# A change to a kernel

A Trainium2 kernel in raw Bass. Each change is traced through the code before it is run; then its result is given, and at the end why.

## The inputs

From the reference program:

~~~python
D_MODEL = 2048
BATCH = 1
SEQ = 256
DEPTH = 1
POOL_WINDOWS = (2, 4, 8, 16)
POOL_GROUPS = 4
POOL_WIDTH = D_MODEL // 2
POOL_GROUP_DIM = POOL_WIDTH // POOL_GROUPS
GLA_HEADS = 4
GLA_KEY_DIM = D_MODEL // 2
GLA_VALUE_DIM = D_MODEL
GLA_HEAD_K = GLA_KEY_DIM // GLA_HEADS
GLA_HEAD_V = GLA_VALUE_DIM // GLA_HEADS
GLA_GATE_RANK = 16
GLA_GATE_TAU = 16.0
GLA_CHUNK = 64
D_FF = -(-8 * D_MODEL // (3 * 256)) * 256
N_BRANCHES = 2
EPS = 1e-6
IN_SIZES = (POOL_WIDTH, GLA_KEY_DIM, GLA_KEY_DIM, GLA_VALUE_DIM, GLA_GATE_RANK, GLA_VALUE_DIM, N_BRANCHES * D_MODEL)
D_IN = sum(IN_SIZES)
DEPTH_2 = 2
MEM_TOKENS = 256
ROPE_THETA = 10000.0
Q_BLOCK = 128
MLA_HEADS = D_MODEL // 256
QK_NOPE_DIM = 128
QK_ROPE_DIM = 64
QK_HEAD_DIM = QK_NOPE_DIM + QK_ROPE_DIM
V_HEAD_DIM = 128
Q_LORA_RANK = D_MODEL // 4
KV_LORA_RANK = D_MODEL // 8
MLA_WIDTH = MLA_HEADS * V_HEAD_DIM
CONV_WIDTH = D_MODEL // 4
CONV_K = 3
MEM_HEADS = 4
MEM_HEAD_DIM = D_MODEL // 16
def setup_inputs(seed=0):
    out = dict(first_inputs(seed))
    for name, value in second_inputs(seed + 1).items():
        if name != "x":
            out[name + "_2"] = value
    return out
def setup_inputs(seed=0):
    import zlib
    import numpy as np
    out = dict(_drawn_inputs(seed))
    spreads = {}
    factors = {'b_branch_gates': 8.0,
     'q_norm_g_2': 8.0,
     'kv_norm_g_2': 8.0,
     'mem_norm_g_2': 8.0,
     'post_norm_g_2': 3.627}
    for name, (base, spread) in spreads.items():
        noise = np.random.default_rng([zlib.crc32(name.encode()), seed]).standard_normal(out[name].shape)
        drawn = base * np.exp(spread * noise) if base else spread * noise
        out[name] = __import__('jax').numpy.asarray(drawn.astype(out[name].dtype))
    for name, factor in factors.items():
        out[name] = (out[name] * factor).astype(out[name].dtype)
    return out
~~~

## The kernel

This version passes the check below. Parts that the changes do not touch are left out, as marked.

~~~python
from contextlib import ExitStack
import numpy as np
import concourse.bass as bass
from concourse import mybir
F32 = mybir.dt.float32
F32R = mybir.dt.float32r
I32 = mybir.dt.int32
ACT = mybir.ActivationFunctionType
ALU = mybir.AluOpType
AX = mybir.AxisListType
T = 256
DM = 2048
KD = DM // 128
# ... lines 14 to 19 stand in the diff
C_END = C_INV + 32
GAINS = {}
_at = 0
for _n, _w in (("mix_pre", 16), ("ffn_pre", 16), ("pre0", 16), ("pre1", 16), ("mem0", 16), ("mem1", 16),
               ("q0", 4), ("q1", 4), ("kv0", 2), ("kv1", 2), ("gla", 4), ("pool", 8), ("conv0", 12), ("conv1", 12)):
    GAINS[_n] = (_at, _w)
    _at += _w
G_END = _at
def shape_constants():
    c = np.zeros((128, C_END), np.float32)
    c[:, C_ID:C_ID + 128] = np.eye(128, dtype=np.float32)
    for l, m in enumerate(LEVELS):
# ... lines 32 to 45 left out
    for g, w in enumerate((2, 4, 8, 16)):
# ... lines 47 to 52 left out
class Queues:
# ... lines 54 to 64 left out
    def put(self, engine, stage, fn, waits, by=1):
        sem = self.sem(stage)
        need = {}
        for w in waits:
            if w is not None:
                need[w[0]] = max(need.get(w[0], 0), w[1])
        for name, value in need.items():
            if self.waited[engine].get(name, 0) < value:
                self.waited[engine][name] = value
                self.engines[engine].wait_ge(self.sems[name], value)
        self.count[stage] += by
        fn(self.engines[engine]).then_inc(sem, by)
        return stage, self.count[stage]
    def pe(self, fn, *waits, stage="pe_bg"):
        return self.put("tensor", stage, fn, waits)
    def dve(self, fn, *waits, stage="dve_bg"):
        return self.put("vector", stage, fn, waits)
    def act(self, fn, *waits, stage="act_bg"):
        return self.put("scalar", stage, fn, waits)
    def pool(self, fn, *waits, stage="pool"):
        return self.put("gpsimd", stage, fn, waits)
    def dma(self, stage, out, in_, *waits):
        return self.put("sync", stage, lambda e: e.dma_start(out, in_), waits, by=16)
class Halves:
    def __init__(self, h, l):
        self.h, self.l, self.ready, self.read = h, l, {}, None
class Group:
    def __init__(self, act, cols, kts, per, fin, gain=None):
        self.act, self.cols, self.kts, self.per, self.fin, self.gain = act, cols, kts, per, fin, gain
# ... lines 94 to 99 stand in the diff
def build(nc, a, cst, cpool, gains, out):
    with ExitStack() as ctx:
        q = Queues(nc, ctx)
        base = 1152
        def at(name, shape, off, dt=F32):
            return nc.alloc_sbuf_tensor_at(name, shape, dt, offset=base + int(off * 1024))
        ident = at("ident", [128, 128], 0)
        gain = at("gain", [128, G_END], 0.5)
        st = at("st", [128, 256], 1.5)
        junk = at("junk", [128, 512], 2.5)
# ... lines 110 to 113 left out
        wh = [at(f"wh{i}", [128, 1024], 36 + 4 * i, F32R) for i in range(NSPLIT)]
        wl = [at(f"wl{i}", [128, 1024], 52 + 4 * i, F32R) for i in range(NSPLIT)]
        RA, RB, RC = 68, 100, 132
        def halves(name, nk, off_h, off_l):
            return Halves(at(name + "h", [128, nk, T], off_h, F32R), at(name + "l", [128, nk, T], off_l, F32R))
        pm = [ctx.enter_context(nc.psum_tensor(f"pm{i}", [128, 2, 512], F32)) for i in range(2)]
        pb = {i: ctx.enter_context(nc.psum_tensor(f"pb{i}", [128, 512], F32)) for i in (4, 5, 6, 7)}
        pm_free = [(), ()]
        bank_free = {4: (), 5: (), 6: (), 7: ()}
        busy = set()
        done = {}
        def acquire(*banks):
            for b in banks:
                if b not in busy:
                    busy.add(b)
                    return b
            return None
        def release(b, *tokens):
            bank_free[b] = tokens
            busy.discard(b)
        cols = [0]
        def stat(n):
            cols[0] += n
            return st[:, cols[0] - n:cols[0]]
        gens = []
        def spawn(g):
            gens.append(g)
        def pump():
            for g in list(gens):
                try:
                    next(g)
                except StopIteration:
                    gens.remove(g)
        def until(cond):
            n = 0
            while not cond():
                assert gens and n < 20000, "nothing left to wait for"
                pump()
                n += 1
        def gcol(name, i):
            o = GAINS[name][0] + i
            return gain[:, o:o + 1]
        t_c = [q.dma("d_c0", ident[:, :], cst[:, C_ID:C_ID + 128])]
        def split(ps_view, dst, kt0, n, gname, gi, toks):
            if gname is None:
                h = q.act(lambda e: e.activation(dst.h[:, kt0:kt0 + n, :], ps_view, ACT.Copy), *toks, stage="act_h")
                l = q.dve(lambda e: e.tensor_tensor(dst.l[:, kt0:kt0 + n, :], ps_view,
                                                    dst.h[:, kt0:kt0 + n, :].bitcast(F32), ALU.subtract),
                          h, stage="dve_l")
# ... lines 163 to 165 left out
            hs = []
            for j in range(n):
                hs.append(q.act(lambda e, j=j: e.activation(dst.h[:, kt0 + j, :], ps_view[:, j, :], ACT.Copy,
                                                      scale=gcol(gname, gi + j)), *toks, t_gain, stage="act_h"))
# ... lines 170 to 175 left out
        def transposes(src, toks, nft, dst, kt0, gname=None, gi=0, free=(), after=None, lead=2):
            pending = None
            yield from turns(lead)
            def evacuate(p):
                b, i, n, t = p
                view = pb[b][:, 0:n * T].rearrange("p (n t) -> p n t", t=T)
                l = split(view, dst, kt0 + i, n, gname, gi + i, (t, *free))
                release(b, l)
# ... lines 184 to 190 left out
                def run(e, i=i, n=n, b=b):
                    for j in range(n):
                        for half in range(2):
                            o = j * T + half * 128
                            ins = e.transpose(pb[b][:, o:o + 128], src(i + j, half), ident[:, :])
                    return ins
# ... lines 197 to 204 left out
        def copy_transposed(src, toks, nft, dst, put, free=(), after=None):
            yield from turns(2)
            for i in range(0, nft, 2):
# ... lines 208 to 210 left out
                def run(e, i=i, n=n, b=b):
                    for j in range(n):
                        for half in range(2):
                            o = j * T + half * 128
                            ins = e.transpose(pb[b][:, o:o + 128], src(i + j, half), ident[:, :])
                    return ins
# ... lines 217 to 224 left out
        def rstd(parts, n, toks, into):
            width = parts[1]
            s = parts[0]
            if n > 1:
                r = stat(2)
                t = q.dve(lambda e: e.tensor_reduce(r, s.rearrange("p (h c) -> p h c", h=2), AX.X, ALU.add), *toks)
                s2, toks = r, (t,)
            else:
                s2 = s
            v = stat(2)
            t = q.dve(lambda e: e.tensor_scalar(v, s2, 1.0 / width, EPS, ALU.mult, ALU.add), *toks)
            return q.pool(lambda e: e.tensor_tensor(into, v, neg_half, ALU.pow), t, t_nh)
        junk_t = [None]
        def squares(src, ssout, *toks):
            n = 1
            for d in src.shape[1:]:
                n *= d
            junk_t[0] = q.act(lambda e: e.activation(junk[:, 0:n], src, ACT.Square, accum_out=ssout),
                              *toks, junk_t[0])
            return junk_t[0]
        slabs, split_done, raw_count = [], [], [0]
        pe_done = []
        loads = {}
        def load(j):
            g, kts = slabs[j]
            r = raw[j % NRAW][:, 0:len(kts) * g.n].rearrange("p (k n) -> p k n", n=g.n)
            free = split_done[j - NRAW] if j >= NRAW else None
            o = 0
            for ap, w in g.cols:
                loads[j] = q.dma(f"d_w{j % NRAW}", r[:, :, o:o + w],
                                 ap[kts[0] * 128:(kts[-1] + 1) * 128, :].rearrange("(k p) n -> p k n", p=128), free)
                o += w
        def emit_split(j):
            g, kts = slabs[j]
            n = len(kts) * g.n
            r, h, l = raw[j % NRAW], wh[j % NSPLIT], wl[j % NSPLIT]
            free = pe_done[j - NSPLIT] if j >= NSPLIT else None
            if g.gain is None:
                th = q.act(lambda e: e.activation(h[:, 0:n], r[:, 0:n], ACT.Copy), loads[j], free, stage="act_w")
                tl = q.dve(lambda e: e.tensor_tensor(l[:, 0:n], r[:, 0:n], h[:, 0:n].bitcast(F32), ALU.subtract),
                           th, stage="dve_w")
            else:
                for i, k in enumerate(kts):
                    s = slice(i * g.n, (i + 1) * g.n)
                    th = q.act(lambda e, s=s, k=k: e.activation(h[:, s], r[:, s], ACT.Copy, scale=gcol(g.gain, k)),
                               loads[j], free, t_gain, stage="act_w")
                for i, k in enumerate(kts):
                    s = slice(i * g.n, (i + 1) * g.n)
                    tl = q.dve(lambda e, s=s, k=k: e.scalar_tensor_tensor(
                        l[:, s], r[:, s], gcol(g.gain, k), h[:, s].bitcast(F32), ALU.mult, ALU.subtract),
                        th, t_gain, stage="dve_w")
            split_done.append(tl)
            if j + NRAW < len(slabs):
                load(j + NRAW)
        def stream(groups):
            for g in groups:
                for i in range(0, len(g.kts), g.per):
                    slabs.append((g, g.kts[i:i + g.per]))
            for j in range(NRAW):
                load(j)
                if j in (1, 2, 3):
                    load_x(len(t_x))
            for f in late_loads:
                spawn(f())
            pump()
            pump()
            n, pair = 0, 0
            for g in groups:
                until(lambda: pm_free[pair] is not None)
# ... lines 294 to 335 stand in the diff
        late_loads = []
        x_in = a["x"].rearrange("b (h p) d -> p (b h) d", p=128)
        X0 = at("x0", [128, 2, DM], RC)
        t_x = []
        def load_x(c):
            t_x.append(q.dma(f"d_xc{c}", X0[:, :, c * 512:(c + 1) * 512], x_in[:, :, c * 512:(c + 1) * 512]))
        load_x(0)
        t_gain = q.dma("d_g", gain[:, :], gains)
        neg_half = stat(2)
        t_nh = q.pool(lambda e: e.memset(neg_half, -0.5))
        hT = halves("hT", 16, RA, RA + 16)
        rs1 = stat(2)
        ss1 = stat(8)
        def start():
            toks = []
            g = transposes(lambda ft, half: X0[:, half, ft * 128:(ft + 1) * 128], lambda ft: (t_x[ft // 4],), 16, hT, 0,
                           "mix_pre", lead=0, after=lambda t: done.update(x0T=t))
            def sums(c, half):
                toks.append(squares(X0[:, half, c * 512:(c + 1) * 512], ss1[:, half * 4 + c:half * 4 + c + 1], t_x[c]))
            for i, _ in enumerate(g):
                if i > 0:
                    sums((i - 1) // 2, (i - 1) % 2)
                yield
            sums(3, 1)
            done["x0sq"] = toks[-1]
            done["rs1"] = rstd((ss1, DM), 4, toks, rs1)
        spawn(start())
# ... lines 363 to 365 left out
        dT = at("dT", [128, 8, T], RB + 16)
        poolM = at("poolM", [128, 2, 4, T], RC + 16)
        wpool = at("wpool", [128, 8, T], RC + 24)
        paT = halves("paT", 8, RC + 32, RC + 40)
        def fin_p(c):
            def fin(acc, tok, free_now):
# ... lines 372 to 374 left out
                for half in range(2):
                    t = q.act(lambda e, half=half: e.activation(
                        p_tm[:, half, c * 512:(c + 1) * 512], acc[:, half, :], ACT.Copy, scale=rs1[:, half:half + 1]),
                        tok, done["rs1"])
                free_now(t)
                yield from turns(2)
                for i in range(2):
# ... lines 382 to 384 left out
                    def run(e, ft0=ft0, b=b):
                        for j in range(2):
                            for h in range(2):
                                ins = e.matmul(pb[b][:, j * T:(j + 1) * T], p_tm[:, h, (ft0 + j) * 128:(ft0 + j + 1) * 128],
                                               poolM[:, h, ft0 // 2, :], start=(h == 0), stop=(h == 1))
                        return ins
# ... lines 391 to 394 left out
                    def run2(e, ft0=ft0, b=b):
                        for j in range(2):
                            for h in range(2):
                                ins = e.matmul(pb[b][:, j * T:(j + 1) * T], wpool[:, ft0 + h, j * 128:(j + 1) * 128],
# ... lines 399 to 494 left out
        oT.ready = {}
# ... lines 496 to 501 left out
        E = at("E", [128, 2, 8, T], RB + 16)
# ... lines 503 to 511 left out
            def fin(acc, tok, free_now):
                while done["head"] < h - 2 or (s := take4()) is None:
                    yield
                i, f = s
                S = ring4[i]
                for half in range(2):
                    t = q.act(lambda e, half=half: e.activation(S[:, half, :], acc[:, half, :], ACT.Copy,
                                                                scale=rs1[:, half:half + 1]), tok, done["rs1"], *f)
                free_now(t)
                w = (done["x0T"], done["x0sq"], done["pool_pe"])
                last = []
                def put(ft, c, tr):
                    hin[h, "q" if ft < 2 else "k"] = c
                    last.append(tr)
                yield from copy_transposed(lambda ft, half: S[:, half, ft * 128:(ft + 1) * 128], (t,), 4,
                                           lambda i, n: (HQ if i == 0 else HK)[h][:, :, :], put, free=w)
                ring4_free[s[0]] = (last[-1],)
            return fin
        def fin_v(h):
            def fin(acc, tok, free_now):
                for half in range(2):
                    t = q.act(lambda e, half=half: e.activation(HV[h][:, half, :], acc[:, half, :], ACT.Copy,
                                                                scale=rs1[:, half:half + 1]), tok, done["rs1"],
                              done["x0T"], done["x0sq"], done["pool_pe"])
                free_now(t)
                hin[h, "v"] = t
                yield
                spawn(head(h))
# ... lines 540 to 542 left out
            def fin(acc, tok, free_now):
                while (s := take4()) is None:
                    yield
                i, f = s
                for half in range(2):
                    t = q.act(lambda e, half=half: e.activation(ring4[i][:, half, :], acc[:, half, :], ACT.Silu,
                                                                scale=rs1[:, half:half + 1]), tok, *f)
                free_now(t)
                rsil[h] = (i, t)
                yield
# ... lines 553 to 575 left out
                        def sums(e):
                            e.matmul(pb[b][:, :], laH[:, half, c0:c0 + 128], cM[:, o:o + 512], start=True, stop=False)
                            return e.matmul(pb[b][:, :], laL[:, half, c0:c0 + 128], cM[:, o:o + 512], start=False, stop=True)
# ... lines 579 to 697 left out
        def fin_gate(c, br):
# ... lines 699 to 701 left out
            def fin(acc, tok, free_now):
                bt = bi_in[n]
                while (s := take4()) is None:
                    yield
                r, f = s
                G = ring4[r]
                for half in range(2):
                    t = q.dve(lambda e, half=half: e.scalar_tensor_tensor(
                        G[:, half, :], acc[:, half, :], rs1[:, half:half + 1], BI[i][:, :], ALU.mult, ALU.add), tok, bt, *f)
                free_now(t)
                yield from turns(2)
                load_bias(n + 2, t)
                t = q.act(lambda e: e.activation(G[:, :, :], G[:, :, :], ACT.Sigmoid), t)
                gate_in[c, br] = (r, t)
                yield
            return fin
        def fin_branch(c, br):
            def fin(acc, tok, free_now):
# ... lines 720 to 722 left out
                G = ring4[r]
# ... lines 724 to 742 left out
        X = at("X", [128, 2, DM], RC)
# ... lines 744 to 749 left out
        x2T = halves("x2T", 16, RB, RB + 16)
# ... lines 751 to 753 left out
        def fin_out(c, WOt, BCt, bct, ssq, tag, prior=()):
            def fin(acc, tok, free_now):
# ... lines 756 to 760 left out
                cs = slice(c * 512, (c + 1) * 512)
                if c == 3:
# ... lines 763 to 767 left out
                    for half in range(2):
                        t = q.pool(lambda e, half=half: e.tensor_tensor(WOt[:, half, cs], WOt[:, half, cs], BCt[:, cs],
                                                                        ALU.mult), t, bct())
                else:
                    for half in range(2):
                        t = q.dve(lambda e, half=half: e.tensor_tensor(WOt[:, half, cs], acc[:, half, :], BCt[:, cs],
                                                                       ALU.mult), *w, bct(), *[p() for p in prior])
# ... lines 775 to 778 left out
        def residual(tag, WOt, Xt, ssq, xt, dstT, gname, sq_next, rs_next, free, out_dma=False):
            while any((tag, c) not in done for c in range(4)) or (tag == "wo1" and "X" not in done):
                yield
            r, tr = done["r", tag]
            txs = {}
            sq = []
            def add(c, pieces=1):
                for i in range(pieces):
                    w = 512 // pieces
                    add_piece(c, slice(c * 512 + i * w, c * 512 + (i + 1) * w), i)
            def add_piece(c, cs, i):
                for half in range(2):
                    txs[c, half, i] = txs[c, half] = q.dve(lambda e, half=half: e.scalar_tensor_tensor(
                        Xt[:, half, cs], WOt[:, half, cs], r[:, half:half + 1], Xt[:, half, cs], ALU.mult, ALU.add),
                        tr, done[tag, c][0], xt())
            if out_dma:
                o = out.rearrange("b (h p) d -> p (b h) d", p=128)
                for c in range(4):
                    add(c)
                    for half in range(2):
                        done["out"] = q.dma("d_out", o[:, half, c * 512:(c + 1) * 512],
                                            Xt[:, half, c * 512:(c + 1) * 512], txs[c, half])
# ... lines 801 to 804 left out
            yield from turns(9 if tag == "wo1" else 0)
            add(0, 2)
            for c in range(4):
                for i, _ in enumerate(transposes(lambda ft, half: Xt[:, half, (4 * c + ft) * 128:(4 * c + ft + 1) * 128],
                                      lambda ft: arrived(c, ft), 4, dstT, 4 * c, gname, 4 * c, free=free(),
                                                 after=lastt.append, lead=0)):
                    if i == 1 and c < 3:
                        add(c + 1)
                    yield
                for half in range(2):
                    sq.append(squares(Xt[:, half, c * 512:(c + 1) * 512],
# ... lines 816 to 821 stand in the diff
        def reload_x(w):
            for c in range(4):
                yield from turns(3)
                t = q.dma("d_x", X[:, :, c * 512:(c + 1) * 512], x_in[:, :, c * 512:(c + 1) * 512], *w)
            done["X"] = t
        def mem_prep():
            while ("mix", 3) not in done:
                yield
            yield from turns(8)
            w = (done["yb"], done["mix", 3])
            m_in = a["mem_2"].rearrange("b (h p) d -> p (b h) d", p=128)
            tm = []
            for c in range(4):
                yield from turns(3)
                tm.append(q.dma(f"d_m{c}", MEM[:, :, c * 512:(c + 1) * 512], m_in[:, :, c * 512:(c + 1) * 512], *w))
            spawn(reload_x(w))
            yield from turns(6)
            sq = []
            i = 0
            for _ in transposes(lambda ft, half: MEM[:, half, ft * 128:(ft + 1) * 128], lambda ft: (tm[ft // 4],), 16, memT, 0,
                                free=(hT.read,), lead=2):
                if i < 8:
                    half, c = i // 4, i % 4
                    sq.append(squares(MEM[:, half, c * 512:(c + 1) * 512], ssm[:, half * 4 + c:half * 4 + c + 1], tm[c]))
                i += 1
                yield
            done["rsm"] = rstd((ssm, DM), 4, sq, rsm)
        ssm, rsm = stat(8), stat(2)
        MST = [at(f"mst{i}", [128, 2, 512], 188 + 4 * i) for i in range(2)]
        def fin_mk(l):
            def fin(acc, tok, free_now):
                while "rsm" not in done:
                    yield
                S = MST[l]
                for half in range(2):
                    t = q.act(lambda e, half=half: e.activation(S[:, half, :], acc[:, half, :], ACT.Copy,
                                                                scale=rsm[:, half:half + 1]), tok, done["rsm"])
                free_now(t)
                def put(ft, c, tr):
                    done["mkT", l] = c
                yield from copy_transposed(lambda ft, half: S[:, half, ft * 128:(ft + 1) * 128], (t,), 4,
                                           lambda i, n: mkT[l][:, i:i + n, :], put)
            return fin
        def fin_mv(l):
            def fin(acc, tok, free_now):
                while "rsm" not in done:
                    yield
                for half in range(2):
                    t = q.act(lambda e, half=half: e.activation(mv[l][:, half, :], acc[:, half, :], ACT.Copy,
                                                                scale=rsm[:, half:half + 1]), tok, done["rsm"])
                free_now(t)
                done["mv", l] = t
                yield
            return fin
        facc = at("facc", [128, 2, DM], RC + 16)
# ... lines 877 to 879 left out
        BC2 = at("BC2", [128, DM], RA + 24)
        ssf, ss3, rs3 = stat(8), stat(8), stat(2)
# ... lines 882 to 890 left out
        def fin_fgate(c):
            def fin(acc, tok, free_now):
                while (s := take2(fst_free)) is None or ("rs", "wo1") not in done:
                    yield
                i, f = s
                for half in range(2):
                    t = q.act(lambda e, half=half: e.activation(FST[i][:, half, :], acc[:, half, :], ACT.Silu,
                                                                scale=rs2[:, half:half + 1]), tok, done["rs", "wo1"], *f)
                free_now(t)
                fhold[c] = (i, t)
                yield
            return fin
        def fin_fup(c, part, kt0):
            def fin(acc, tok, free_now):
                while c not in fhold:
                    yield
                i, tg = fhold[c]
                S = FST[i]
                for half in range(2):
                    t = q.dve(lambda e, half=half: e.scalar_tensor_tensor(
                        S[:, half, :], acc[:, half, :], rs2[:, half:half + 1], S[:, half, :], ALU.mult, ALU.mult), tok, tg)
                free_now(t)
                yield
                lastt = []
                dst = fT[part % 2]
                if kt0 == 0:
                    dst.ready.clear()
                    dst.free = dst.read
                yield from transposes(lambda ft, half: S[:, half, ft * 128:(ft + 1) * 128], lambda ft: (t,), 4, dst, kt0,
                                      free=(dst.free, memT.read, done["xT", "wo1"][1]), after=lastt.append)
                fst_free[i] = (lastt[-1],)
# ... lines 922 to 953 left out
        xT3 = halves("xT3", 16, RB, RB + 16)
# ... lines 955 to 972 left out
        WO2 = at("WO2", [128, 2, DM], RC + 16)
        BC3 = at("BC3", [128, DM], RC + 36)
# ... lines 975 to 1025 left out
        def rope(src, dst, heads, toks, free):
# ... lines 1027 to 1034 left out
            t1 = q.dve(lambda e: e.tensor_tensor(v[1], x2, sb_, ALU.mult))
            q.dve(lambda e: e.tensor_tensor(v[2], x2, cb, ALU.mult))
            t2 = q.dve(lambda e: e.tensor_tensor(v[3], x1, sb_, ALU.mult))
# ... lines 1038 to 1043 left out
        def layer(l):
# ... lines 1045 to 1122 left out
                def fin(acc, tok, free_now):
                    while not need_rs():
                        yield
                    for half in range(2):
                        t = q.act(lambda e, half=half: e.activation(gates[g][:, half, :], acc[:, half, :], ACT.Silu,
                                                                    scale=rs[:, half:half + 1]), tok, rs_tok(), *prior(),
                                  done.get(("gate_free", g)))
                    free_now(t)
                    ent["gate", g] = t
                    yield
                return fin
            def attend(lane, scores, keys, v, scale, gate_ap, gate_key, kt, extra):
# ... lines 1135 to 1138 left out
                P, PT = Pt[lane], PTt[lane]
                parts = scores
                def run(e):
                    for qh in range(2):
                        for n, (ql, kr) in enumerate(parts):
                            ins = e.matmul(pb[bank][:, qh * T:qh * T + T], ql(qh), kr, start=(n == 0),
                                           stop=(n == len(parts) - 1))
                    return ins
# ... lines 1147 to 1333 left out
            def fin_gb(acc, tok, free_now):
# ... lines 1335 to 1337 left out
                for half in range(2):
                    t = q.dve(lambda e, half=half: e.scalar_tensor_tensor(
                        Gt[:, half, :], acc[:, half, :], rs[:, half:half + 1], Gt[:, half, :], ALU.mult, ALU.mult),
                        tok, ent["gate", 2])
                free_now(t)
                yield
                while "conv" not in ent:
                    yield
                for i in range(0, 4, 2):
                    while (b := acquire(6, 7)) is None:
                        yield
                    def run(e, i=i, b=b):
                        for j in range(2):
                            for half in range(2):
                                ins = e.transpose(pb[b][:, j * T + half * 128:j * T + half * 128 + 128],
                                                  Gt[:, half, (i + j) * 128:(i + j) * 128 + 128], ident[:, :])
                        return ins
                    t1 = q.pe(run, t, *bank_free[b], stage="pe_t")
                    yield
                    cv = cT[:, i:i + 2, :]
                    t2 = q.dve(lambda e, cv=cv, b=b: e.tensor_tensor(
                        cv, pb[b][:, :].rearrange("p (n t) -> p n t", t=T), cv, ALU.mult), t1, ent["conv"])
                    release(b, t2)
                    th = q.act(lambda e, cv=cv, i=i: e.activation(yT.h[:, 8 + i:10 + i, :], cv, ACT.Copy), t2, qlT.read, *prior())
                    tl = q.dve(lambda e, cv=cv, i=i: e.tensor_tensor(
                        yT.l[:, 8 + i:10 + i, :], cv, yT.h[:, 8 + i:10 + i, :].bitcast(F32), ALU.subtract), th)
                    yT.ready[8 + i] = yT.ready[9 + i] = tl
                    done["gate_free", 2] = t1
            out_l = l == 1
            sso = stat(8)
            def fin_o(c):
                inner = fin_out(c, WO2, BC3, lambda: done.get(("bco", l)), sso, f"lay{l}",
                                prior=(lambda: ent["att", 0], lambda: ent["att", 1]))
                def fin(acc, tok, free_now):
                    yield from inner(acc, tok, free_now)
                return fin
            def G(act, w, c0, n, fin, kts, per=2):
                return Group(act, [(w[:, c0:c0 + n], n)], kts, per, fin)
            k16 = list(range(16))
            gs = [G(xT3, w_i, oq, 512, fin_ql, k16), G(xT3, w_i, okv, 320, fin_kv, k16),
                  G(xT3, w_i, oqm, 512, fin_qm, k16), G(xT3, w_i, ogt + 1536, 512, fin_gt(3), k16)]
            uq = [G(qlT, w_q, 384 * j, 384, fin_uq(j), list(range(4))) for j in range(4)]
            ukv = [G(kvT, w_kv, 512 * j, 512, fin_ukv(j), [0, 1]) for j in range(4)]
            gt = [G(xT3, w_i, ogt + 512 * j, 512, fin_gt(j), k16) for j in range(3)]
            gs += [uq[0], gt[0], uq[1], ukv[0], gt[1], uq[2], ukv[1], gt[2], uq[3], ukv[2],
                   G(xT3, w_i, ogc, 512, fin_gc, k16), ukv[3], G(xT3, w_i, oxi, 512, fin_xi, k16),
# ... lines 1384 to 1390 stand in the diff
            return lanes[lane]
        rs4, ss4 = stat(2), stat(8)
        k16 = list(range(16))
        def G(act, w, c0, n, fin, kts=k16, per=2, gain=None):
            return Group(act, [(w[:, c0:c0 + n], n)], kts, per, fin, gain)
        groups = [G(hT, w_in, o_p + 512 * c, 512, fin_p(c)) for c in range(2)]
        groups.append(G(hT, w_in, o_g, 16, fin_g, per=16))
        groups[-1].swap = True
        for h in range(4):
            groups.append(Group(hT, [(w_in[:, o_q + 256 * h:o_q + 256 * h + 256], 256),
# ... lines 1401 to 1411 left out
        def mark_fin(acc, tok, free_now):
            done["yb"] = tok
            spawn(mem_prep())
            spawn(rope_tables())
            yield from f0(acc, tok, free_now)
        mark.fin = mark_fin
        w_out = a["w_out"][0]
        for c in range(4):
            groups.append(G(mixT, w_out, 512 * c, 512,
                            fin_out(c, WO, BC, lambda: done.get("bc1"), ssw, "wo1")))
        last_out = groups[-1]
        f1 = last_out.fin
        def out_fin(acc, tok, free_now):
            spawn(residual("wo1", WO, X, ssw, lambda: done["X"], x2T, "ffn_pre", ss2, rs2, lambda: (mixT.read,)))
            yield from f1(acc, tok, free_now)
        last_out.fin = out_fin
# ... lines 1428 to 1430 left out
        wg, wu, wd = a["w_ffn_gate"][0], a["w_ffn_up"][0], a["w_ffn_down"][0]
        parts = [(0, 3), (3, 3), (6, 3), (9, 2)]
        def gate_up(part):
            c0, n = parts[part]
            return [g for i in range(n) for g in (
                G(x2T, wg, 512 * (c0 + i), 512, fin_fgate(c0 + i)),
                G(x2T, wu, 512 * (c0 + i), 512, fin_fup(c0 + i, part, 4 * i)))]
        def down(part):
            c0, n = parts[part]
            rows = wd[c0 * 512:(c0 + n) * 512, :]
# ... lines 1441 to 1463 stand in the diff
        def l1_fin(acc, tok, free_now):
            spawn(residual("lay1", WO2, X, sso1, lambda: None, None, None, None, None, None, out_dma=True))
            yield from f4(acc, tok, free_now)
        last_l1.fin = l1_fin
        stream(groups)
        block = ctx.enter_context(nc.Block())
        @block.sync
        def _(sync):
            sync.wait_ge(q.sems["d_out"], done["out"][1])
# ... lines 1473 to 1475 left out
def layout(inputs):
    cols = {
        "mix_pre": inputs["norm_mix_pre"][0], "ffn_pre": inputs["norm_ffn_pre"][0],
        "pre0": inputs["pre_norm_g_2"][0], "pre1": inputs["pre_norm_g_2"][1],
# ... lines 1480 to 1485 left out
    return np.ascontiguousarray(np.concatenate([np.asarray(cols[n]).reshape(-1, 128).T for n in GAINS], axis=1))
def kernel(**inputs):
# ... lines 1488 to 1499 left out
    out = nc.dram_tensor("out_0", (1, T, DM), F32, kind="ExternalOutput").ap()
# ... lines 1501 to 1503 left out
~~~

## The check

Each version is built for the chip and then run in the instruction-level simulator with its race detector on. The run must end, and the outputs must be finite and agree with the reference within bounds. A version can fail by a data race, a semaphore race, a deadlock, NaN or inf, wrong values, a read of memory that it has not written, or a refusal by the build. The simulator fills memory that was never written with NaN and refuses most reads of bytes that still belong to an earlier tile.

## Change 1, to the kernel above

~~~diff
--- before.py
+++ after.py
@@ -14,6 +14,7 @@
 DFF = 5632
 EPS = 1e-6
 NRAW, NSPLIT, AHEAD = 6, 4, 3
+TAIL_TURNS = 6
 LEVELS = (64, 32, 16, 8, 4, 2, 1)
 TWO_PI = 6.283185307179586
 C_ID, C_M, C_MASK, C_INV = 0, 128, 128 + 1536, 128 + 1536 + 448
@@ -94,6 +95,7 @@
         self.n = sum(w for _, w in cols)
         self.renews = ()
         self.swap = False
+        self.halves_first = self.halves_last = False
 def turns(n):
     for _ in range(n):
         yield
@@ -294,42 +296,83 @@
                 acc, free = pm[pair], pm_free[pair]
                 pm_free[pair] = None
                 first, last = g.kts[0], g.kts[-1]
-                for i in range(0, len(g.kts), g.per):
-                    kts = g.kts[i:i + g.per]
+                chunks = [g.kts[i:i + g.per] for i in range(0, len(g.kts), g.per)]
+                toks, fin = {}, None
+                def products(e, o, k, half, h, l, s):
+                    t = slice(half * 128, half * 128 + 128)
+                    e.matmul(o, g.act.h[:, k, t], h[:, s], start=(k == first), stop=False)
+                    e.matmul(o, g.act.h[:, k, t], l[:, s], start=False, stop=False)
+                    return e.matmul(o, g.act.l[:, k, t], h[:, s], start=False, stop=(k == last))
+                def finish(g=g, acc=acc, toks=toks, pair=pair, tok=None):
+                    def free_now(*t):
+                        pm_free[pair] = t
+                    yield from g.fin(acc, toks if g.halves_last else tok, free_now)
+                def advance(f):
+                    if next(f, done) is done:
+                        if f in gens:
+                            gens.remove(f)
+                    elif f not in gens:
+                        spawn(f)
+                i = 0
+                while i < len(chunks):
                     while len(split_done) <= min(n + min(AHEAD, 1 + n // 2), len(slabs) - 1):
                         emit_split(len(split_done))
-                    h, l = wh[n % NSPLIT], wl[n % NSPLIT]
-                    for m, k in enumerate(kts):
-                        until(lambda: k in g.act.ready)
-                        def run(e, k=k, m=m, h=h, l=l):
-                            s = slice(m * g.n, (m + 1) * g.n)
-                            if g.swap:
-                                o = acc[0:g.n, 0, 0:T]
-                                e.matmul(o, h[:, s], g.act.h[:, k, :], start=(k == first), stop=False)
-                                e.matmul(o, l[:, s], g.act.h[:, k, :], start=False, stop=False)
-                                return e.matmul(o, h[:, s], g.act.l[:, k, :], start=False, stop=(k == last))
-                            for half in range(2):
-                                t = slice(half * 128, half * 128 + 128)
-                                o = acc[:, half, 0:g.n]
-                                e.matmul(o, g.act.h[:, k, t], h[:, s], start=(k == first), stop=False)
-                                e.matmul(o, g.act.h[:, k, t], l[:, s], start=False, stop=False)
-                                ins = e.matmul(o, g.act.l[:, k, t], h[:, s], start=False, stop=(k == last))
-                            return ins
-                        tok = q.pe(run, split_done[n], g.act.ready[k], *free, stage="pe_w")
-                        free = ()
-                        pump()
-                    pe_done.append(tok)
-                    n += 1
+                    tail = g.halves_last and i == len(chunks) - NSPLIT
+                    by_half = (g.halves_first and i == 0) or tail
+                    if not by_half:
+                        h, l = wh[n % NSPLIT], wl[n % NSPLIT]
+                        for m, k in enumerate(chunks[i]):
+                            until(lambda: k in g.act.ready)
+                            def run(e, k=k, m=m, h=h, l=l):
+                                s = slice(m * g.n, (m + 1) * g.n)
+                                if g.swap:
+                                    o = acc[0:g.n, 0, 0:T]
+                                    e.matmul(o, h[:, s], g.act.h[:, k, :], start=(k == first), stop=False)
+                                    e.matmul(o, l[:, s], g.act.h[:, k, :], start=False, stop=False)
+                                    return e.matmul(o, h[:, s], g.act.l[:, k, :], start=False, stop=(k == last))
+                                for half in range(2):
+                                    ins = products(e, acc[:, half, 0:g.n], k, half, h, l, s)
+                                return ins
+                            tok = q.pe(run, split_done[n], g.act.ready[k], *free, stage="pe_w")
+                            free = ()
+                            pump()
+                        pe_done.append(tok)
+                        n += 1
+                        i += 1
+                        continue
+                    if tail:
+                        for act in g.renews:
+                            if act is not g.act:
+                                act.ready.clear()
+                    for half in range(2):
+                        for j in range(NSPLIT):
+                            h, l = wh[(n + j) % NSPLIT], wl[(n + j) % NSPLIT]
+                            for m, k in enumerate(chunks[i + j]):
+                                until(lambda: (k, half) in g.act.ready or k in g.act.ready)
+                                ready = g.act.ready.get((k, half)) or g.act.ready[k]
+                                s_ = slice(m * g.n, (m + 1) * g.n)
+                                tok = q.pe(lambda e: products(e, acc[:, half, 0:g.n], k, half, h, l, s_),
+                                           split_done[n + j], ready, *free, stage="pe_w")
+                                free = ()
+                                pump()
+                            if half == 1:
+                                pe_done.append(tok)
+                                if len(split_done) < len(slabs) and j < NSPLIT - 1:
+                                    emit_split(len(split_done))
+                        if tail:
+                            toks[half] = tok
+                        if half == 0 and tail:
+                            fin = finish()
+                            advance(fin)
+                    n += NSPLIT
+                    i += NSPLIT
                 g.act.read = tok
                 for act in g.renews:
-                    act.ready.clear()
-                def finish(g=g, acc=acc, tok=tok, pair=pair):
-                    def free_now(*toks):
-                        pm_free[pair] = toks
-                    yield from g.fin(acc, tok, free_now)
-                f = finish()
-                if next(f, done) is not done:
-                    spawn(f)
+                    if act is g.act or not g.halves_last:
+                        act.ready.clear()
+                if fin is None:
+                    fin = finish(tok=tok)
+                advance(fin)
                 pair = 1 - pair
             while gens:
                 pump()
@@ -816,6 +859,89 @@
                                       sq_next[:, half * 4 + c:half * 4 + c + 1], txs[c, half]))
             done["rs", tag] = rstd((sq_next, DM), 4, sq, rs_next)
             done["xT", tag] = (lastt[-1], sq[-1])
+        def fin_tail(tag, WOt, Xt, BCt, bct, ssq, dstT, gname, sq_next, rs_next, prior=(), sums=None, free=None):
+            cl = slice(1536, 2048)
+            sq, ended = [], []
+            def fin(acc, toks, free_now):
+                ev = []
+                for half in range(2):
+                    while half not in toks or not bct():
+                        yield
+                    tok, col = toks[half], ssq[:, half * 4 + 3:half * 4 + 4]
+                    if sums is not None:
+                        t = q.dve(lambda e: e.tensor_tensor(WOt[:, half, cl], acc[:, half, :], WOt[:, half, cl], ALU.add),
+                                  tok, sums())
+                        ts = squares(WOt[:, half, cl], col, t)
+                    else:
+                        ts = squares(acc[:, half, :], col, tok)
+                        t = q.act(lambda e: e.activation(WOt[:, half, cl], acc[:, half, :], ACT.Copy), tok,
+                                  *[p() for p in prior])
+                    ev.append(t)
+                    if half == 1:
+                        free_now(*ev)
+                    s1, v1, r = stat(1), stat(1), stat(1)
+                    tr = q.dve(lambda e: e.tensor_reduce(s1, ssq[:, half * 4:half * 4 + 4], AX.X, ALU.add), ts)
+                    tr = q.dve(lambda e: e.tensor_scalar(v1, s1, 1.0 / DM, EPS, ALU.mult, ALU.add), tr)
+                    tr = q.pool(lambda e: e.tensor_tensor(r, v1, neg_half[:, 0:1], ALU.pow), tr, t_nh)
+                    tp = q.pool(lambda e: e.tensor_tensor(WOt[:, half, cl], WOt[:, half, cl], BCt[:, cl], ALU.mult),
+                                t, ts, bct())
+                    spawn(chain(half, r, tr, tp))
+                    yield
+            def chain(half, r, tr, tp):
+                tx = {}
+                th = slice(half * 128, half * 128 + 128)
+                def add(c, i):
+                    cs = slice(c * 512 + i * 256, c * 512 + i * 256 + 256)
+                    tx[c, i] = q.dve(lambda e: e.scalar_tensor_tensor(
+                        Xt[:, half, cs], WOt[:, half, cs], r[:, 0:1], Xt[:, half, cs], ALU.mult, ALU.add),
+                        tr, tp if c == 3 else done[tag, c][0])
+                def evacuate(p):
+                    i, b, t = p
+                    hs = []
+                    for j in range(2):
+                        k = 2 * i + j
+                        hs.append(q.act(lambda e: e.activation(dstT.h[:, k, th], pb[b][:, j * 128:j * 128 + 128], ACT.Copy,
+                                                               scale=gcol(gname, k)), t, t_gain, free(), stage="act_h"))
+                    for j in range(2):
+                        k = 2 * i + j
+                        l = q.dve(lambda e: e.scalar_tensor_tensor(
+                            dstT.l[:, k, th], pb[b][:, j * 128:j * 128 + 128], gcol(gname, k),
+                            dstT.h[:, k, th].bitcast(F32), ALU.mult, ALU.subtract), hs[-1], t_gain, stage="dve_l")
+                        dstT.ready[k, half] = l
+                        if half == 1:
+                            dstT.ready[k] = l
+                    release(b, l)
+                add(0, 0)
+                add(0, 1)
+                yield from turns(TAIL_TURNS)
+                pending = None
+                for i in range(8):
+                    c = i // 2
+                    while (b := acquire(6, 7)) is None:
+                        if pending:
+                            evacuate(pending)
+                            pending = None
+                        yield
+                    def run(e):
+                        for j in range(2):
+                            k = 2 * i + j
+                            ins = e.transpose(pb[b][:, j * 128:j * 128 + 128], Xt[:, half, k * 128:k * 128 + 128], ident[:, :])
+                        return ins
+                    t = q.pe(run, tx[c, i % 2], t_c[0], *bank_free[b], stage="pe_t")
+                    if pending:
+                        evacuate(pending)
+                    pending = (i, b, t)
+                    if c < 3:
+                        add(c + 1, i % 2)
+                    if i % 2 == 1:
+                        sq.append(squares(Xt[:, half, c * 512:c * 512 + 512], sq_next[:, half * 4 + c:half * 4 + c + 1],
+                                          tx[c, 1]))
+                    yield
+                evacuate(pending)
+                ended.append(half)
+                if len(ended) == 2:
+                    done["rs", tag] = rstd((sq_next, DM), 4, sq, rs_next)
+            return fin
         ssw, ss2, rs2 = stat(8), stat(8), stat(2)
         def bcast(name, dst, src, *w):
             done[name] = q.dma("d_bc", dst[:, :], src.broadcast_to([128, DM]), *w)
@@ -1384,7 +1510,7 @@
                    G(xT3, w_i, ogb, 512, fin_gb, k16)]
             ko = [12, 13, 14, 15, 0, 1, 2, 3, 4, 5, 8, 9, 10, 11, 6, 7]
             gs += [G(yT, w_o, 512 * c, 512, fin_o(c), ko) for c in range(4)]
-            return gs, sso
+            return gs, sso, (lambda: ent["att", 0], lambda: ent["att", 1])
         qmT = at("qmT", [128, 4, T], RC + 28)
         lanes = [[stat(2) for _ in range(4)] for _ in range(2)]
         def stat2(lane):
@@ -1441,23 +1567,26 @@
             return [G(fT[part % 2], rows, 512 * c, 512, fin_down(part, c), list(range(4 * n))) for c in range(4)]
         groups += gate_up(0) + gate_up(1) + down(0) + gate_up(2) + down(1) + gate_up(3) + down(2) + down(3)
         last_ffn = groups[-1]
-        f2 = last_ffn.fin
-        def ffn_fin(acc, tok, free_now):
-            spawn(residual("ffn", facc, X, ssf, lambda: None, xT3, "pre0", ss3, rs3, lambda: (x2T.read,)))
-            yield from f2(acc, tok, free_now)
-            done["prior", 0] = tok
+        last_ffn.halves_last = True
+        ffn_tail = fin_tail("ffn", facc, X, BC2, lambda: done.get("bc2"), ssf, xT3, "pre0", ss3, rs3,
+                            sums=lambda: done["facc", 3], free=lambda: x2T.read)
+        def ffn_fin(acc, toks, free_now):
+            yield from ffn_tail(acc, toks, free_now)
+            done["prior", 0] = toks[1]
         last_ffn.fin = ffn_fin
-        g0, sso0 = layer(0)
+        g0, sso0, att0 = layer(0)
         groups += g0
         last_l0 = groups[-1]
-        f3 = last_l0.fin
-        def l0_fin(acc, tok, free_now):
-            spawn(residual("lay0", WO2, X, sso0, lambda: None, xT3, "pre1", ss4, rs4, lambda: (xT3.read,)))
-            yield from f3(acc, tok, free_now)
-            done["prior", 0] = done["prior", 1] = tok
+        g0[0].halves_first = last_l0.halves_last = True
+        l0_tail = fin_tail("lay0", WO2, X, BC3, lambda: done.get(("bco", 0)), sso0, xT3, "pre1", ss4, rs4,
+                           prior=att0, free=lambda: xT3.read)
+        def l0_fin(acc, toks, free_now):
+            yield from l0_tail(acc, toks, free_now)
+            done["prior", 0] = done["prior", 1] = toks[1]
         last_l0.fin = l0_fin
         last_l0.renews = (xT3, yT, qlT, kvT)
-        g1, sso1 = layer(1)
+        g1, sso1, _ = layer(1)
+        g1[0].halves_first = True
         groups += g1
         last_l1 = groups[-1]
         f4 = last_l1.fin
~~~

### Trace

1. The hunks, in order.
   - Constant `TAIL_TURNS = 6`, and Group flags `halves_first`, `halves_last`.
   - `stream`: matmul order over slabs `wh/wl`, `pm` halves, `split_done`, `pe_done`, `ready`, and when fins start.
   - `fin_tail`: WOt, Xt, `ssq`, `dstT`, banks 6 and 7, small `stat` columns, with the existing semaphore stages.
   - `layer` also returns the two attention-token lambdas.
   - The last ffn group and last layer-0 group use `fin_tail`. The first group of each layer gets `halves_first`.

2. Is the split supply enough for four slabs at once? At slab n, with n well above 4, the loop runs while `len(split_done) <= n + 3`. It leaves n+4 entries, so `split_done[n + j]` exists for j = 0..3. wh and wl have four slots, and n..n+3 occupy each once. In half 1, `pe_done.append(tok)` adds entry n+j, then `emit_split` makes slab n+4+j, whose wait is `pe_done[n+j]`. For j = 0, 1, 2 that entry has just been appended, and its token is the half-1 read, the last reader of that slot. Slab n+7 is split on the next outer trip against `pe_done[n+3]`. Half 0's reads are earlier counts of the same `pe_w` stage, and the Trainium skill says matmuls complete in program order. Closed.

3. Do the trip counts fit? The last down group has part (9, 2), so 8 k values, per=2 and 4 chunks. `i == len(chunks) - NSPLIT` gives i = 0, so the whole group goes by half. The layer-0 output group has 16 k values and 8 chunks. The tail begins at i = 4, with k = 4,5 | 8,9 | 10,11 | 6,7 after 12..15 and 0..3. k == last is 7, reached once per half. The first group of a layer takes i = 0..3 by half (k 0..7), then k 8..15 ordinarily. `start` is set once per half, at k == 0.

4. Can half 0's evacuation meet half 1's matmuls in a bank? `pm` is [128, 2, 512] in F32, so each half is exactly 2 KiB, one bank. `fin_tail` waits on `toks[0]` and reads `acc[:, 0, :]` while PE writes `acc[:, 1, :]`. `free_now(*ev)` comes only at half 1, with a token per half. In the layer case ACT reads acc twice, and the copy's `act_bg` count is above that of the square. In the ffn case only DVE reads acc. The first half-0 product waits for `free`, which covers both banks. No two engines share a bank.

5. Could a fin be advanced wrongly? After half 0, `advance(fin)` runs it to its first yield and spawns it. During half 1's eight pumps it sits at `while half not in toks`. Once `toks[1]` is set, the next `advance` emits half 1, and the following pump sets `done["prior", ...]`. If `bct()` is late it yields and stays in gens. `finish` binds g, acc, toks and pair as defaults. The lambdas over loop variables run inside `put` immediately, so late binding is harmless.

6. Clearing of `ready`. At the layer-0 tail `renews = (xT3, yT, qlT, kvT)`. xT3, qlT and kvT are cleared before half 0, hence before any chain writes `dstT.ready[k, 0]`. At group end `act is g.act or not g.halves_last` clears yT only, so the new xT3 keys survive. The tail's own waits use yT.ready, which is still intact.

7. Does `dstT.ready[k]`, set by half 1 only, also cover half 0? A wait on `dve_l` at that count covers all earlier `dve_l` issues. Chain 0 is spawned a half-pass of 8 pumps before chain 1, and both wait six turns. Chain 0 also stands earlier in `gens`. When both banks are taken, a chain evacuates its pending bank and yields. Chain 0 then picks first, so contention costs it at most a slot now and then, not eight. Half 0's k is therefore issued before half 1's k. Each `dve_l` waits for `hs[-1]`, so the h part is also complete. Neither chain can keep both banks, since `if pending: evacuate(pending)` after each transpose releases the earlier one; the failed `acquire` path releases the pending one.

8. Index check in `chain`. `i` covers columns i·256 to i·256+256. `add(c, i % 2)` covers c·512 + (i%2)·256, the same range: i = 0 gives 0..255, i = 5 gives 1280..1535, i = 7 gives 1792..2047. The next chunk's add is issued at i while c < 3, so tx[3,1] exists at i = 7. Squares use tx[c,1], whose `dve_bg` count is above tx[c,0]'s. PSUM tiles use columns 0..255 of a 512-column bank. ACT reads first, DVE after `hs[-1]`, and PE reuses after `l`.

9. Scalar chain. `ssq[:, half*4 : half*4+4]` gets columns c = 0..3. Each square waits on `junk_t[0]`, so `ts` covers the earlier ones if issued. Group c = 2's fin has at least eight pumps before the reduce. Its body for ffn is left out. `tensor_reduce`, `tensor_scalar` and the pool pow each wait for the preceding token, and the pool operands are all SBUF. Columns per tail: 2 × 3 = 6, against 4 inside `rstd` plus 2 for r, so `st` should not grow if the old fin used that form.

10. In-place WOt at c = 3. ffn: DVE writes after `done["facc", 3]`, ACT squares after `t`, and pool multiplies after `t` and `ts`. Layer: ACT copies after both attention tokens, and pool follows. `add(3, ...)` waits on `tp`; other chunks wait on `done[tag, c][0]`, the form `residual` used. The sums branch relies on a key named `facc`, whose setter is left out.

11. Overwriting xT3. For ffn, `free` is `x2T.read`, the last gate/up read of the same region at RB. For layer 0 it is `xT3.read`, set by the last projection group. h waits for it, and l waits for h. fT and yT are filled while x2T and xT3 respectively are live, so the earlier half-0 writes should not reach data half 1 still reads.

12. Did the removed `residual` take a needed token away? It set `done["xT", tag]`, `done["r", tag]` and, through the fin, `done[tag, 3]`. The printed use is `done["xT", "wo1"]`, whose residual remains. Layer buffers over facc, such as qmT at RC+28, are reached after `rs`. That now waits on all eight squares, which follow every add of both halves. A reader of the ffn or lay0 keys in the left-out layer lines cannot be excluded. BC3's reload for layer 1 is also there.

13. Deadlock by issue order: every wait names a token already issued, so no cycle of engines forms. The build-time `until` needs chains to progress, and they need only banks 6 and 7 and keys from earlier fins.

14. Weighing. No printed line gives a fault. The riskiest access is the full-width read of xT3 under `ready[k]` from half 1 alone, closed by the cumulative `dve_l` stage together with chain 0's lead. Next is slab reuse in half 1, closed by `pe_done.append(tok)` before `emit_split`. What remains is a hidden use of a dropped key or a BC3 wait. The forecast is a pass.

Verdict before the run: it passes the check (chance of passing: 80 in 100).

### Result

The version passed the check.

## Why change 1 passed

A near version failed with a data race:

~~~text
PsumBankConflict: PSUM bank conflict (core 0): Activation READ(pm0) and the earlier PE WRITE(pm0) both use PSUM bank 1, partitions 0-31, and nothing orders them: the earlier instruction is PE instruction #8957 and engine Activation is only synchronized with PE instructions through #8950.
Prior Instruction I-16993 :  PE Matmult out=[dt.float32@pm0_set+512:[[1024, 128], [1, 512]]] in=[dt.float32r@wh2_64_set:[[1024, 128], [1, 512]], dt.float32r@yTh_144_set+2176:[[4096, 128], [1, 128]]] start_tensor_calc=False stop_tensor_calc=False tile_size=(128, 128) tile_position=(0, 0) 
[cut]
~~~

From that version to this one (the hunks that bear on the fault; one other is left out):

~~~diff
--- before.py
+++ after.py
@@ -304,8 +304,8 @@
                     e.matmul(o, g.act.h[:, k, t], l[:, s], start=False, stop=False)
                     return e.matmul(o, g.act.l[:, k, t], h[:, s], start=False, stop=(k == last))
-                def finish(g=g, acc=acc, pair=pair):
+                def finish(g=g, acc=acc, toks=toks, pair=pair, tok=None):
                     def free_now(*t):
                         pm_free[pair] = t
-                    yield from g.fin(acc, toks if g.halves_last else toks[1], free_now)
+                    yield from g.fin(acc, toks if g.halves_last else tok, free_now)
                 def advance(f):
                     if next(f, done) is done:
@@ -333,12 +334,12 @@
                                     ins = products(e, acc[:, half, 0:g.n], k, half, h, l, s)
                                 return ins
-                            toks[1] = q.pe(run, split_done[n], g.act.ready[k], *free, stage="pe_w")
+                            tok = q.pe(run, split_done[n], g.act.ready[k], *free, stage="pe_w")
                             free = ()
                             pump()
-                        pe_done.append(toks[1])
+                        pe_done.append(tok)
                         n += 1
                         i += 1
                         continue
-                    if g.halves_last and i > 0:
+                    if tail:
                         for act in g.renews:
                             if act is not g.act:
@@ -359,16 +360,17 @@
                                 if len(split_done) < len(slabs) and j < NSPLIT - 1:
                                     emit_split(len(split_done))
-                        toks[half] = tok
-                        if half == 0 and g.halves_last and i > 0:
+                        if tail:
+                            toks[half] = tok
+                        if half == 0 and tail:
                             fin = finish()
                             advance(fin)
                     n += NSPLIT
                     i += NSPLIT
-                g.act.read = toks[1]
+                g.act.read = tok
                 for act in g.renews:
                     if act is g.act or not g.halves_last:
                         act.ready.clear()
                 if fin is None:
-                    fin = finish()
+                    fin = finish(tok=tok)
                 advance(fin)
                 pair = 1 - pair
~~~

The fragile point is the two-stage fin of a `halves_last` group. `advance(fin)` starts it after half 0. Later pumps resume it at `while half not in toks`, while PE still accumulates half 1 into the second bank of `acc`. It is safe only if `toks[1]` cannot exist before half 1's last product.

In this version ordinary chunks write a plain `tok`, and `toks[half] = tok` stands under `if tail:`, after all four slabs of that half. `toks = {}` is fresh per group.

The near version wrote `toks[1] = q.pe(run, ...)` in every ordinary chunk. The layer-0 output group has 8 chunks, so chunks 0 to 3 left a stale `toks[1]` before the tail at 4. The resumed fin then read half 1 with that old token.

The message agrees: the PE write goes to `pm0_set+512`, which is half 1 and bank 1. `yTh` offset 2176 is 8·256 + 128, so k = 8, half 1, a product inside the tail. Activation was synchronized only through #8950, not #8957. The last ffn group has 4 chunks, so its by-half pass begins at i = 0; there the near version's `i > 0` was false, and its fin was not started between the halves.

The rule that two engines may not touch one bank and quadrant unordered comes from the message and from the Trainium skill's PSUM page. The stale dictionary entry comes from the code.

The trace in hindsight. The forecast was right. Steps 4 and 5 decided it: separate banks per half, and the fin held at `while half not in toks`. Neither asked who else writes `toks`; the missing closing line is the ordinary chunk's plain `tok = q.pe(run, ...)`, which leaves `toks[half] = tok` in the tail as the only writer, and step 14 ranked other accesses as riskiest.

Step 12 is false in "It set `done["xT", tag]`, `done["r", tag]`": `residual` reads that second key, in `r, tr = done["r", tag]`; its setter is not printed.

Step 7's lead of chain 0 under bank contention is an estimate. Steps 9, 11 and 12 leaned on left-out fins, placements and readers. The pass settles in the simulator the doubts about a dropped key, the BC3 wait and the `facc` key; on a chip, not run.

To carry over. When a consumer generator starts midway through a producer loop and waits for a key in a token dictionary, list every line that writes that key and check that none runs before the final write to that PSUM bank.
